# A change to a kernel

A Trainium2 kernel in raw Bass. Each change is traced through the code before it is run; then its result is given, and at the end why.

## The inputs

From the reference program:

~~~python
D_MODEL = 1024
BATCH = 1
SEQ = 2048
DEPTH = 1
DEC_BATCH = 8
DEC_SEQ = 16
PAST_LEN = 512
CHUNK = 64
HEAD_DIM = 64
N_FOX_HEADS = 8
FOX_WIDTH = N_FOX_HEADS * HEAD_DIM
SSM_CH_PER_GROUP = 16
SSM_GROUPS = 16
SSM_WIDTH = SSM_GROUPS * SSM_CH_PER_GROUP
SSM_STATE = 64
N_MEM_HEADS = 4
MEM_WIDTH = N_MEM_HEADS * HEAD_DIM
N_MEM = 256
MIX_WIDTH = FOX_WIDTH + SSM_WIDTH + MEM_WIDTH
Q_BLOCK = 128
EPS = 1e-6
IN_SIZES = (FOX_WIDTH, FOX_WIDTH, FOX_WIDTH, FOX_WIDTH, N_FOX_HEADS, SSM_WIDTH, SSM_WIDTH, MEM_WIDTH, MEM_WIDTH)
IN_COLS = 4 * FOX_WIDTH + N_FOX_HEADS + 2 * SSM_WIDTH + 2 * MEM_WIDTH
kernel_name = "hybrid_fox_s5_memory_stream_step"
~~~

The reference program's inputs, by name, type and shape:

~~~text
x_prompt: float32 [1, 2048, 1024]
x_sample: float32 [8, 16, 1024]
mem_prompt: float32 [1, 256, 1024]
cache_fox_k: float32 [1, 8, 512, 8, 64]
cache_fox_v: float32 [1, 8, 512, 8, 64]
cache_fox_logf: float32 [1, 8, 512, 8]
state_ssm_re: float32 [1, 8, 16, 64]
state_ssm_im: float32 [1, 8, 16, 64]
cache_mem_k: float32 [1, 8, 256, 4, 64]
cache_mem_v: float32 [1, 8, 256, 4, 64]
norm_g: float32 [1, 1024]
w_in: float32 [1, 1024, 3080]
b_forget: float32 [1, 8]
fox_q_norm: float32 [1, 64]
fox_k_norm: float32 [1, 64]
ssm_a_re: float32 [1, 16, 64]
ssm_a_im: float32 [1, 16, 64]
ssm_log_dt: float32 [1, 16]
ssm_b_re: float32 [1, 16, 64, 16]
ssm_b_im: float32 [1, 16, 64, 16]
ssm_c_re: float32 [1, 16, 16, 64]
ssm_c_im: float32 [1, 16, 16, 64]
ssm_d: float32 [1, 16, 16]
w_glu: float32 [1, 256, 256]
b_glu: float32 [1, 256]
mem_norm: float32 [1, 1024]
w_mem_kv: float32 [1, 1024, 512]
mem_q_norm: float32 [1, 64]
mem_k_norm: float32 [1, 64]
w_out: float32 [1, 1024, 1024]
~~~

## The kernel

This version passes the check below. Parts that the changes do not touch are left out, as marked.

~~~python
from contextlib import ExitStack
import numpy as np
import concourse.bass as bass
from concourse import mybir
P = 128
D_MODEL = 1024
KC = D_MODEL // P
SEQ = 2048
DEC_BATCH = 8
DEC_SEQ = 16
TOKENS = SEQ + DEC_BATCH * DEC_SEQ
TILES = TOKENS // P
PROMPT_TILES = SEQ // P
PAST = 512
HD = 64
FOX_HEADS = 8
FOX = FOX_HEADS * HD
GROUPS = 16
CH = 16
SSM = GROUPS * CH
STATE = 64
MEM_HEADS = 4
MEM = MEM_HEADS * HD
N_MEM = 256
EPS = 1e-6
MASKED = -1e30
C_FQ, C_FK, C_FV, C_FG = 0, FOX, 2 * FOX, 3 * FOX
C_FF = 4 * FOX
C_SU = C_FF + FOX_HEADS
C_SG = C_SU + SSM
C_MQ = C_SG + SSM
C_MG = C_MQ + MEM
C_END = C_MG + MEM
# ... lines 34 to 36 left out
ALU = mybir.AluOpType
ACT = mybir.ActivationFunctionType
AX = mybir.AxisListType
class Place:
    def __init__(self, nc, stack, prefix):
        self.nc, self.stack, self.prefix, self.sems = nc, stack, prefix, []
        stack.callback(self.clear)
    def clear(self):
        if self.sems:
            self.nc.clear_and_free_semaphores(self.sems)
            self.nc.all_engine_barrier()
    def sb(self, name, shape, dt=F32):
        return self.stack.enter_context(self.nc.sbuf_tensor(f"{self.prefix}_{name}", shape, dt))
    def ps(self, name, shape, dt=F32):
        return self.stack.enter_context(self.nc.psum_tensor(f"{self.prefix}_{name}", shape, dt))
    def sem(self, name):
        self.sems.append(self.nc.alloc_semaphore(name=f"{self.prefix}_{name}"))
        return self.sems[-1]
def fl(ap):
    return ap.bitcast(F32)
def hold(eng, sem, value, s_held):
    eng.wait_ge(sem, value)
    eng.sem_inc(s_held, 1)
# ... lines 60 to 79 left out
    def __init__(self, kind, n, nat=None, last=None, gain=None, scale=1.0, scratch=None, bias=None):
        self.kind, self.n, self.nat, self.last = kind, n, nat, last
        self.gain, self.scale, self.scratch, self.bias = gain, scale, scratch, bias
        self.heads = n // HD
def project(nc, K, name, sources, w_runs, w_dram, gain_dram, groups, schedule, banks_turned):
# ... lines 85 to 88 left out
    KT = banks_turned
    with ExitStack() as stack:
        a = Place(nc, stack, name)
        wh, wl = a.sb("wh", [P, KC, ncols], F32R), a.sb("wl", [P, KC, ncols], F32R)
        RAW = 3
# ... lines 94 to 154 left out
        def rows(t):
            if isinstance(t, int) and t >= sources[0][1]:
                return sources[1][0]
            return sources[0][0][bass.ts(t, P), :]
        def tiles(eng, body):
            for t in range(2):
                body(t, t)
            if looped:
                with eng.Fori(1, looped // 2) as i:
                    for u in range(2):
                        body(i * 2 + u, u)
            for t in range(max(looped, 2), ntiles):
                body(t, t % 2)
        def last_tile(t):
            return isinstance(t, int) and t == ntiles - 1
        def bank(t, k):
            return k % 2 if KT % 2 == 0 else (t * KT + k) % 2
        def turned_pieces(g):
            return [p for p in groups[g] if p.kind in ("heads", "turned")]
        block = stack.enter_context(nc.Block())
        @block.sync
        def _(sp):
# ... lines 177 to 197 left out
            def body(t, u):
# ... lines 199 to 202 left out
                for step in schedule:
                    if step[0] == "G":
                        for p in groups[step[1]]:
                            if p.nat:
                                sp.wait_ge(p.s_stage, t + 1)
                                sp.dma_start(p.nat(t), p.stage[:, u, :]).then_inc(p.s_out[u], 16)
                            if p.last is not None and last_tile(t):
                                sp.wait_ge(p.s_stage, t + 1)
                                sp.dma_start(p.last, p.stage[:, u, :]).then_inc(p.s_out[u], 16)
# ... lines 212 to 228 left out
        def _(pe):
            def turn_x(t, u):
                pe.wait_ge(s_x[u], (t - u) * 8 + 16)
                pe.wait_ge(s_xtl, t * 2)
                for h in range(2):
                    for c in range(4):
                        at = (4 * h + c) * P
                        last = nc.tensor.transpose(xt_ps[h][:, c, :], x[:, u, at:at + P], K.ident[:, :])
                    last.then_inc(s_xt, 1)
            def products_as_weights_come():
                for c in range(KC):
                    pe.wait_ge(s_wl, c + 1)
                    at = 0
                    for g, pieces in enumerate(groups):
                        n = sum(p.n for p in pieces)
                        for k, (xs, ws) in enumerate(((xth, wh), (xtl, wh), (xth, wl))):
                            last = nc.tensor.matmul(g_ps[g][:, 0:n], xs[:, 0, c, :], ws[:, c, at:at + n],
                                                    start=(c == 0 and k == 0), stop=(c == KC - 1 and k == 2))
                        if c == KC - 1:
                            last.then_inc(s_g[g], 1)
                        at += n
            first_product = next(step for step in schedule if step[0] == "G")
            def body(t, u):
                for step in schedule:
                    if step[0] == "X" and not last_tile(t):
                        turn_x(t + 1, 1 - u)
                    if step[0] == "G":
# ... lines 256 to 258 left out
                        pe.wait_ge(s_xtl, (t + 1) * 2)
                        if isinstance(t, int) and t == 0:
                            if step == first_product:
                                products_as_weights_come()
# ... lines 263 to 265 left out
                        for c in range(KC):
                            for k, (xs, ws) in enumerate(((xth, wh), (xtl, wh), (xth, wl))):
                                last = nc.tensor.matmul(g_ps[g][:, 0:n], xs[:, u, c, :], ws[:, c, at:at + n],
                                                        start=(c == 0 and k == 0), stop=(c == KC - 1 and k == 2))
                        last.then_inc(s_g[g], 1)
                    if step[0] == "T":
# ... lines 272 to 292 left out
        def _(act):
            act.sem_inc(s_tev, 1)
            def split_x(t, u):
                for h in range(2):
                    act.wait_ge(s_xt, t * 2 + h + 1)
                    nc.scalar.activation(xth[:, u, 4 * h:4 * h + 4, :], xt_ps[h][:, :, :], ACT.Copy).then_inc(s_xth, 1)
                act.wait_ge(s_x[u], (t - u) * 8 + 16)
                act.wait_ge(s_ssq, t)
                nc.scalar.activation(squares[:, :], x[:, u, :], ACT.Square, accum_out=ssq[:, u:u + 1]).then_inc(s_ssq, 1)
# ... lines 302 to 306 left out
            def body(t, u):
                for step in schedule:
                    if step[0] == "X" and not last_tile(t):
                        split_x(t + 1, 1 - u)
                    if step[0] == "G":
# ... lines 312 to 360 left out
        def _(dve):
            def split_x(t, u):
                for h in range(2):
                    dve.wait_ge(s_xth, t * 2 + h + 1)
                    nc.vector.tensor_tensor(xtl[:, u, 4 * h:4 * h + 4, :], xt_ps[h][:, :, :],
                                            fl(xth[:, u, 4 * h:4 * h + 4, :]), ALU.subtract).then_inc(s_xtl, 1)
# ... lines 367 to 392 left out
            def body(t, u):
                for step in schedule:
                    if step[0] == "X" and not last_tile(t):
                        split_x(t + 1, 1 - u)
                    if step[0] == "H":
# ... lines 398 to 438 left out
        def _(pool):
            heads = [p for ps in groups for p in ps if p.kind == "heads"]
            per_tile = 2 + 2 * len(heads)
            def row_rms(t, u, base):
                hold(pool, s_ssq, t + 1, s_held_pool)
                nc.gpsimd.tensor_scalar(var[:, 0:1], ssq[:, u:u + 1], 1.0 / D_MODEL, EPS, ALU.mult,
                                        ALU.add).then_inc(s_pool, 1)
                pool.wait_ge(s_pool, base + 1)
                nc.gpsimd.tensor_tensor(rstd[:, u:u + 1], var[:, 0:1], K.neghalf[:, 0:1], ALU.pow).then_inc(s_pool, 1)
                hold(pool, s_pool, base + 2, s_held_pool)
                nc.gpsimd.tensor_scalar(half[:, u:u + 1], rstd[:, u:u + 1], 0.5, None, ALU.mult).then_inc(s_rstd, 1)
            def body(t, u):
                n = 0
                for step in schedule:
                    base = t * per_tile + 2 + n
                    if step[0] == "X" and not last_tile(t):
                        for s in sum(dve_reads, []):
                            pool.wait_ge(s, t)
# ... lines 457 to 476 left out
def decay_phase(nc, K, D):
    NG = TILES * FOX_HEADS
    with ExitStack() as stack:
# ... lines 480 to 493 left out
        C = FOX_HEADS
        NS = DEC_BATCH * C
# ... lines 496 to 516 left out
        def _(pool):
            nc.gpsimd.memset(ones[:, :], 1.0).then_inc(s_ones, 1)
        @block.scalar
        def _(act):
            act.wait_ge(s_abs, 1)
            nc.scalar.activation(e[:, :], ab[:, :], ACT.Exp, scale=-1.0).then_inc(s_e, 1)
            act.wait_ge(s_e, 1)
            nc.scalar.activation(ab[:, :], e[:, :], ACT.Ln, bias=K.one[:, 0:1]).then_inc(s_ln, 1)
            act.wait_ge(s_sum, 1)
            nc.scalar.activation(hi[:, :], csum[:, :], ACT.Copy).then_inc(s_hi, 1)
# ... lines 527 to 549 left out
        def _(pe):
            pe.wait_ge(s_lf, 1)
            for i in range(4):
                for j in range(4):
                    last = nc.tensor.transpose(ps[i][0:C, j, :], lf[:, (4 * i + j) * C:(4 * i + j + 1) * C],
                                               K.ident[:, :])
                last.then_inc(s_t, 1)
            pe.wait_ge(s_cache, 16 * (PAST // P))
            for k in range(PAST // P):
                last = nc.tensor.transpose(ps[4][0:NS, k, :], cache[:, k, :, :].rearrange("p b h -> p (b h)"),
                                           K.ident[:, :])
            last.then_inc(s_t, 1)
def ssm_phase(nc, K, D, I, O):
    L = 16
    PAIRS = GROUPS // 2
    NB = SEQ // L
    NBS = NB + DEC_BATCH
    J = TOKENS // 8
    PAD = 7 * CH
    LEVELS = NB.bit_length() - 1
    NS = PAIRS * DEC_BATCH
# ... lines 571 to 573 left out
    ROUND = 12582912.0
    RE, IM = 0, 1
    with ExitStack() as stack:
# ... lines 577 to 600 left out
        before = a.sb("before", [P, 2, PAIRS, NBS])
# ... lines 602 to 611 left out
        NA, NLOAD = 2 + 2, 1 + 2 + 2 * PAIRS + 1 + 2 * PAIRS + 2
        CHUNK = GROUPS // 4 * J
        block = stack.enter_context(nc.Block())
        def ys(k):
            return u[:, 4 * k:4 * k + 4, :].rearrange("p g j -> p (g j)")
        @block.sync
        def _(sp):
            def load(dst, src, sem=None):
                sp.dma_start(dst, src).then_inc(sem or s_load, 16)
# ... lines 621 to 698 left out
        def _(dve):
            steps = [0]
            def do(ins):
                steps[0] += 1
                ins.then_inc(s_dve, 1)
                dve.wait_ge(s_dve, steps[0])
            V = nc.vector
            def mul(o, x, y):
                do(V.tensor_tensor(o, x, y, ALU.mult))
            def cmul(o_re, o_im, x_re, x_im, y_re, y_im, p, q):
                mul(p, x_re, y_re)
                mul(q, x_im, y_im)
                do(V.tensor_tensor(o_re, p, q, ALU.subtract))
                mul(p, x_re, y_im)
                mul(q, x_im, y_re)
                do(V.tensor_tensor(o_im, p, q, ALU.add))
# ... lines 715 to 743 left out
            def by_pair(x):
                return x.rearrange("p (g q) -> p g q", g=PAIRS)
# ... lines 746 to 850 left out
        def _(pe):
            T = nc.tensor
            pe.wait_ge(s_load, 16 * NLOAD)
            for k in range(2):
                last = T.transpose(ps[7][:, k * P:(k + 1) * P], craw[:, k, :], K.ident[:, :])
            last.then_inc(s_ct, 1)
            for k in range(2):
                last = T.transpose(ps[6][:, k * NS:(k + 1) * NS], hraw[:, k, :], K.ident[0:NS, 0:NS])
            last.then_inc(s_h0, 1)
            pe.wait_ge(s_wb, 1)
            for g in range(PAIRS):
                if g >= 2:
                    pe.wait_ge(s_mats, g - 1)
                for b in range(2):
                    for r in (RE, IM):
                        at = (2 * b + r) * P
                        last = T.transpose(ps[g % 2][:, at:at + P],
                                           wb[:, r, g, 8 * b:8 * b + 8, :].rearrange("p s q -> p (s q)"), K.ident[:, :])
                last.then_inc(s_wbt, 1)
            pe.wait_ge(s_bc, 1)
            for k in range(PAIRS):
                if k >= 2:
                    pe.wait_ge(s_kread, 2 * (k - 1))
                for r in range(2):
                    rows = slice(r * STATE, (r + 1) * STATE)
                    for c in (RE, IM):
                        last = T.matmul(ps[2 + 2 * r + k % 2][0:CH, 0:L * CH], bbar[rows, c, k, :],
                                        ca[rows, c, k, 0:L, :].rearrange("p t q -> p (t q)"),
                                        start=c == RE, stop=c == IM)
                last.then_inc(s_kern, 1)
            pe.wait_ge(s_kread, 2 * PAIRS)
            pe.wait_ge(s_uin, 16 * 8)
            pe.wait_ge(s_mats, PAIRS)
            for g in range(PAIRS):
                if g >= 2:
                    pe.wait_ge(s_dread, g - 1)
                for r in range(2):
                    for c in (RE, IM):
                        for b in range(2):
                            last = T.matmul(ps[2 + g % 2][r * STATE:(r + 1) * STATE, c * NBS:(c + 1) * NBS],
                                            wbt[:, g, b, c, r * STATE:(r + 1) * STATE],
                                            u[:, 2 * g + r, :].rearrange("p (c b) -> p b c", b=2)[:, b, :],
                                            start=b == 0, stop=b == 1)
                last.then_inc(s_drive, 1)
            pe.wait_ge(s_toep, 16 * 8)
            pe.wait_ge(s_before, 1)
            for g in range(GROUPS):
                if g >= 4:
                    pe.wait_ge(s_yread, g - 3)
                rows = slice(g % 2 * STATE, (g % 2 + 1) * STATE)
                halves = u[:, g, :].rearrange("p (c b) -> p b c", b=2)
                for b in range(2):
                    out = ps[g % 4][:, b * NBS:(b + 1) * NBS]
                    for k in range(b + 1):
                        T.matmul(out, toep[:, g, (b - k) * P:(b - k + 1) * P], halves[:, k, :], start=k == 0, stop=False)
                    for c in (RE, IM):
                        last = T.matmul(out, ca[rows, c, g // 2, 1 + 8 * b:9 + 8 * b, :].rearrange("p t q -> p (t q)"),
                                        before[rows, c, g // 2, :], start=False, stop=c == IM)
                last.then_inc(s_y, 1)
            for k in range(2):
                T.transpose(ps[4][0:PAIRS, k * P:(k + 1) * P], end_p[:, k, :], K.ident[:, :])
                last = T.transpose(ps[5][0:NS, k * P:(k + 1) * P], end_s[:, k, :], K.ident[:, :])
            last.then_inc(s_ends, 1)
            pe.wait_ge(s_yt, 16 * 2)
            for n in range(16):
                m, s = n // 8, n % 8
                if n >= 2:
                    pe.wait_ge(s_gtanh, n - 1)
                for c in range(2):
                    last = T.matmul(ps[n % 2][:, 0:J], wglu[:, c, m * P:(m + 1) * P], K.su[:, c, s, :],
                                    start=c == 0, stop=c == 1)
                last.then_inc(s_glu, 1)
class Block512:
    def __init__(self, h, kind, b, out):
        self.h, self.kind, self.b, self.out = h, kind, b, out
        fox = kind == "fox"
        self.key_blocks = 4 * (b + 1) if fox else N_MEM // P
        self.groups = []
        for r in range(4):
            keys = (4 * b + r + 1) * P if fox else N_MEM
            self.groups += [(r, k0, min(512, keys - k0)) for k0 in range(0, keys, 512)]
        self.tops = len(self.groups) // 4
    def first_query(self, k):
        return max(0, k - 4 * self.b) * P if self.kind == "fox" else 0
    def diagonal(self, k):
        return self.kind == "fox" and k >= 4 * self.b
LEAD = 4
LAG = 1
def attention_schedule(blocks):
    steps = [(s, k) for s, b in enumerate(blocks) for k in range(b.key_blocks)]
    start = [steps.index((s, 0)) for s in range(len(blocks))]
    todo = [(s, n) for s, b in enumerate(blocks) for n in range(len(b.groups))]
    width = [blocks[s].groups[n][2] for s, n in todo]
    total = [sum(len(b.groups) for b in blocks[:s + 1]) for s in range(len(blocks))]
    order, done, rows = [], 0, 0
    def maximum():
        nonlocal done
        s, n = todo[done]
        order.append(("max", s, n))
        done += 1
    def turn_rows():
        nonlocal rows
        while rows < len(blocks) and total[rows] <= done:
            order.append(("row", rows))
            rows += 1
    def value(v):
        if steps[v][1] == 0 and steps[v][0] % (len(blocks) // 2) == 0:
            order.append(("split", steps[v][0]))
        order.append(("value",) + steps[v])
        if v + 1 == len(steps) or steps[v + 1][1] == 0:
            order.append(("copy", steps[v][0]))
        if v and steps[v][1] == 0:
            order.append(("turn", steps[v][0] - 1))
    while done < total[0]:
        maximum()
    turn_rows()
    for g in range(2):
        order.append(("keys",) + steps[g])
    order.append(("low",) + steps[0])
    debt = 0
    for g in range(len(steps)):
        debt += max((sum(width[done:total[s]]) - debt) / (max(start[s] - LEAD, g) - g + 1)
                    for s in range(len(blocks))) if done < len(todo) else 0
        ready = rows < len(blocks) and total[rows] <= done
        if ready and g + 2 < len(steps) and steps[g + 2][0] == rows and steps[g + 2][1] == 0:
            turn_rows()
            ready = False
        if g + 2 < len(steps):
            order.append(("keys",) + steps[g + 2])
        if ready:
            turn_rows()
        must = max([total[s] for s in range(len(blocks)) if start[s] - LEAD <= g], default=0)
        while done < len(todo) and (done < must or debt >= width[done]):
            debt = max(0, debt - width[done])
            maximum()
        if g - LAG >= 2 and steps[g - LAG - 1][1] == 0:
            order.append(("norm", steps[g - LAG - 2][0]))
        if g + 1 < len(steps):
            order.append(("low",) + steps[g + 1])
        if g >= LAG:
            value(g - LAG)
    for v in range(len(steps) - LAG, len(steps)):
        value(v)
    last = len(blocks) - 1
    return order + [("turn", last), ("norm", last)]
def prompt_attention(nc, K, D):
    NPAIR = FOX_HEADS // 2
    MQ = SEQ // 2
    PB = 8
    blocks = [Block512(h, kind, b, out) for h in range(2) for kind, b, out in
              (("fox", 0, 0), ("fox", 1, 1), ("mem", 0, 4), ("fox", 2, 2), ("mem", 1, 5), ("fox", 3, 3))]
    order = attention_schedule(blocks)
    BLOCKS, HALF = len(blocks), len(blocks) // 2
    numbers = {e: m for m, e in enumerate(e for e in order if e[0] in ("max", "row"))}
    NMAX = len(numbers)
    STEPS = sum(b.key_blocks for b in blocks)
    step0 = [sum(b.key_blocks for b in blocks[:s]) for s in range(BLOCKS)]
    assert NMAX % 2 == 0 and STEPS % PB == 0
    ROW_C, ROW_MAX = HD, 96
    with ExitStack() as stack:
        a = Place(nc, stack, "attn")
        qa = [a.sb(f"qa{h}", [P, SEQ], F32R) for h in range(2)]
        qb = [a.sb(f"qb{h}", [ROW_MAX + 1, SEQ], F32R) for h in range(2)]
        ka = [a.sb(f"ka{h}", [P, SEQ], F32R) for h in range(2)]
        kb = [a.sb(f"kb{h}", [ROW_MAX + 1, SEQ], F32R) for h in range(2)]
        v = [a.sb(f"v{h}", [P, PROMPT_TILES, HD + 1]) for h in range(2)]
        mqa = [a.sb(f"mqa{h}", [P, MQ], F32R) for h in range(2)]
        mqb = [a.sb(f"mqb{h}", [HD + 1, MQ], F32R) for h in range(2)]
        mka = [a.sb(f"mka{h}", [P, N_MEM], F32R) for h in range(2)]
        mkb = [a.sb(f"mkb{h}", [HD + 1, N_MEM], F32R) for h in range(2)]
        mv = [a.sb(f"mv{h}", [P, N_MEM // P, HD + 1]) for h in range(2)]
        vh, vl = ([a.sb(f"{k}{h}", [P, PROMPT_TILES, HD + 1], F32R) for h in range(2)] for k in ("vh", "vl"))
        mvh, mvl = ([a.sb(f"{k}{h}", [P, N_MEM // P, HD + 1], F32R) for h in range(2)] for k in ("mvh", "mvl"))
# ... lines 1024 to 1026 left out
        rden = a.sb("rden", [P, 2, 4])
        out = a.sb("out", [P, 2, HALF, 4, HD])
        turned = a.sb("turned", [HD + 1, 512])
        m_ps = [a.ps(f"sm{i}", [P, 512]) for i in range(2)]
# ... lines 1031 to 1040 left out
        LOADS, VLOADS, STORES, FILLS = 6, 7, 2, 6
        block = stack.enter_context(nc.Block())
        def own(i, n, each):
            return i * each + (max(n, 0) + 1)
        @block.sync
        def _(sp):
            with sp.Fori(0, NPAIR) as i:
                for h in range(2):
                    head = i * 2 + h
                    def load(dst, src):
                        sp.dma_start(dst, src).then_inc(s_load[h], 16)
                    def vload(dst, src):
                        sp.dma_start(dst, src).then_inc(s_vload[h], 16)
                    def row(x, lo, hi):
                        return x[bass.ds(head, 1), lo:hi, 0:SEQ].rearrange("o p t -> (o p) t")
                    def mem_row(x, lo, hi, at, n):
                        return x[bass.ds(i, 1), lo:hi, at:at + n].rearrange("o p t -> (o p) t")
                    sp.wait_ge(s_norm, i * BLOCKS + (1 + h * HALF))
                    load(fl(qa[h][:, :]), row(D.q, 0, P))
                    load(fl(ka[h][0:HD, :]), row(D.k, 0, HD))
# ... lines 1061 to 1073 left out
        def _(pe):
            for s in (s_keys, s_value, s_max, s_back):
                pe.sem_inc(s, 1)
            with pe.Fori(0, NPAIR) as i:
                for what, s, *n in order:
# ... lines 1079 to 1081 left out
                    if what == "max":
                        r, k0, width = b.groups[n[0]]
                        m = numbers[what, s, n[0]]
                        bank, q = m_ps[m % 2], slice(q0 + r * P, q0 + (r + 1) * P)
                        if n[0] == 0 and s % HALF == 0:
                            pe.wait_ge(s_fill[h], FILLS)
                            pe.wait_ge(s_load[h], (i + 1) * (16 * LOADS))
                        if n[0] == 0 and s % HALF == 2:
                            pe.wait_ge(s_vload[h], (i + 1) * (16 * VLOADS))
                        pe.wait_ge(s_top, own(i, m - 1, NMAX))
# ... lines 1092 to 1094 left out
                                nc.tensor.matmul(bank[:, width - P:width], K.identb[:, :], K.causal[:, :],
                                                 start=False, stop=False)
                            nc.tensor.matmul(bank[:, 0:width], qb[h][0:ROW_C + 2, q], kb[h][0:ROW_C + 2, k0:k0 + width],
                                             start=False, stop=True).then_inc(s_max, 1)
                        else:
                            nc.tensor.matmul(bank[:, 0:width], mqa[h][:, q], mka[h][:, 0:width], start=True, stop=False)
                            nc.tensor.matmul(bank[:, 0:width], mqb[h][0:HD, q], mkb[h][0:HD, 0:width],
                                             start=False, stop=True).then_inc(s_max, 1)
                    if what == "row":
                        m = numbers[what, s]
                        pe.wait_ge(s_negmax, own(i, s + 1, BLOCKS))
                        pe.wait_ge(s_top, own(i, m - 1, NMAX))
                        for r in range(4):
                            last = nc.tensor.transpose(m_ps[m % 2][0:1, r * P:(r + 1) * P], negmax[:, s % 2, r:r + 1],
                                                       K.ident[:, :])
                        last.then_inc(s_max, 1)
                    if what == "keys":
                        k, g = n[0], step0[s] + n[0]
                        at = b.first_query(k)
                        bank, keys, q = k_ps[g % 3], slice(k * P, (k + 1) * P), slice(q0 + at, q0 + 512)
                        if k == 0:
                            pe.wait_ge(s_top, own(i, numbers["row", s] + 1, NMAX))
                        pe.wait_ge(s_exp, own(i, 2 * (g - 2), 2 * STEPS))
                        if fox:
                            nc.tensor.matmul(bank[:, at:512], ka[h][:, keys], qa[h][:, q], start=True, stop=False)
                            if b.diagonal(k):
                                nc.tensor.matmul(bank[:, at:at + P], K.causal[:, :], K.identb[:, :], start=False, stop=False)
                            nc.tensor.matmul(bank[:, at:512], kb[h][:, keys], qb[h][:, q],
                                             start=False, stop=True).then_inc(s_keys, 1)
                        else:
                            nc.tensor.matmul(bank[:, :], mka[h][:, keys], mqa[h][:, q], start=True, stop=False)
                            nc.tensor.matmul(bank[:, :], mkb[h][:, keys], mqb[h][:, q],
                                             start=False, stop=True).then_inc(s_keys, 1)
                    if what == "value":
                        k, g = n[0], step0[s] + n[0]
                        pe.wait_ge(s_low, own(i, g + 1, STEPS))
                        if k == 0 and s % HALF == 0:
                            pe.wait_ge(s_vl, own(i, 2 * (h + 1), 4))
                        if k == 0:
                            pe.wait_ge(s_copy, own(i, s - 1, BLOCKS))
                        at = b.first_query(k)
                        hi, lo = (vh[h], vl[h]) if fox else (mvh[h], mvl[h])
                        for j, (vals, part) in enumerate(((hi, probs_h), (hi, probs_l), (lo, probs_h))):
                            last = nc.tensor.matmul(v_ps[s % 2][:, at:512], vals[:, k, :], part[:, g % PB, at:512],
                                                    start=(k == 0 and j == 0), stop=(k == b.key_blocks - 1 and j == 2))
                        last.then_inc(s_value, 1)
                    if what == "turn":
                        pe.wait_ge(s_copy, own(i, s + 1, BLOCKS))
                        pe.wait_ge(s_norm, own(i, s, BLOCKS) + HALF)
                        for r in range(4):
                            last = nc.tensor.transpose(o_ps[:, r, :], turned[:, r * P:(r + 1) * P], K.ident[0:HD + 1, 0:HD + 1])
                        last.then_inc(s_back, 1)
        @block.scalar
        def _(act):
            act.sem_inc(s_exp, 1)
            act.sem_inc(s_copy, 1)
            act.sem_inc(s_vh, 1)
            for h in range(2):
                act.sem_inc(s_store[h], 16 * STORES)
            with act.Fori(0, NPAIR) as i:
                def store(h):
                    head = i * 2 + h
                    act.wait_ge(s_norm, own(i, (h + 1) * HALF, BLOCKS) + HALF)
                    act.dma_start(D.fox[0:SEQ, bass.ds(head * HD, HD)].rearrange("(t p) d -> p t d", p=P),
                                  out[:, h, 0:4, :, :].rearrange("p b t d -> p (b t) d")).then_inc(s_store[h], 16)
                    act.dma_start(D.mem[h * MQ:(h + 1) * MQ, bass.ds(i * HD, HD)].rearrange("(t p) d -> p t d", p=P),
                                  out[:, h, 4:6, :, :].rearrange("p b t d -> p (b t) d")).then_inc(s_store[h], 16)
                for what, s, *n in order:
                    if what == "copy":
                        act.wait_ge(s_value, own(i, step0[s] + blocks[s].key_blocks, STEPS))
                        act.wait_ge(s_back, own(i, s, BLOCKS))
                        nc.scalar.activation(turned[:, :], v_ps[s % 2][:, :], ACT.Copy).then_inc(s_copy, 1)
                    if what == "split":
                        h = blocks[s].h
                        act.wait_ge(s_vload[h], (i + 1) * (16 * VLOADS))
                        nc.scalar.activation(vh[h][:, :, :], v[h][:, :, :], ACT.Copy).then_inc(s_vh, 1)
                        nc.scalar.activation(mvh[h][:, :, :], mv[h][:, :, :], ACT.Copy).then_inc(s_vh, 1)
                    if what != "keys":
                        continue
                    g, at = step0[s] + n[0], blocks[s].first_query(n[0])
                    act.wait_ge(s_keys, own(i, g + 1, STEPS))
                    act.wait_ge(s_low, own(i, g - PB + 1, STEPS))
                    nc.scalar.activation(probs[:, g % PB, at:512], k_ps[g % 3][:, at:512], ACT.Exp).then_inc(s_exp, 1)
                    act.wait_ge(s_value, own(i, g - PB + 1, STEPS))
                    nc.scalar.activation(probs_h[:, g % PB, at:512], k_ps[g % 3][:, at:512], ACT.Exp).then_inc(s_exp, 1)
                    if s == HALF + 1 and n[0] == 0:
                        store(0)
                store(1)
            for h in range(2):
                act.wait_ge(s_store[h], 16 * STORES * (1 + NPAIR))
        @block.gpsimd
        def _(pool):
            for h in range(2):
                nc.gpsimd.memset(fl(kb[h][ROW_C:ROW_MAX, :]), 0.0).then_inc(s_fill[h], 1)
                nc.gpsimd.memset(fl(kb[h][ROW_MAX:ROW_MAX + 1, :]), 1.0).then_inc(s_fill[h], 1)
                nc.gpsimd.memset(fl(mkb[h][HD:HD + 1, :]), 1.0).then_inc(s_fill[h], 1)
        @block.vector
        def _(dve):
            for h in range(2):
                nc.vector.memset(fl(qb[h][ROW_C:ROW_MAX, :]), 0.0).then_inc(s_zero, 1)
                dve.wait_ge(s_zero, h + 1)
                nc.vector.memset(fl(qb[h][ROW_C:ROW_C + 2, :]), 1.0).then_inc(s_fill[h], 1)
                nc.vector.memset(v[h][:, :, HD:HD + 1], 1.0).then_inc(s_fill[h], 1)
                nc.vector.memset(mv[h][:, :, HD:HD + 1], 1.0).then_inc(s_fill[h], 1)
            for s in (s_top, s_negmax, s_rden, s_vl, s_low):
                dve.sem_inc(s, 1)
            dve.sem_inc(s_norm, 1 + HALF)
            with dve.Fori(0, NPAIR) as i:
                for what, s, *n in order:
                    b = blocks[s]
                    if what == "max":
                        r, k0, width = b.groups[n[0]]
                        m = numbers[what, s, n[0]]
                        top = tops[:, s % 2, n[0]:n[0] + 1]
                        if n[0] == 0:
                            dve.wait_ge(s_negmax, own(i, s - 1, BLOCKS))
                        dve.wait_ge(s_max, own(i, m + 1, NMAX))
                        nc.vector.tensor_reduce(top, m_ps[m % 2][:, 0:width], AX.X, ALU.max).then_inc(s_top, 1)
                        if n[0] == len(b.groups) - 1:
                            dve.wait_ge(s_top, own(i, m + 1, NMAX))
                            if s >= 2:
                                dve.wait_ge(s_max, own(i, numbers["row", s - 2] + 1, NMAX))
                            nc.vector.tensor_reduce(negmax[:, s % 2, :],
                                                    tops[:, s % 2, 0:4 * b.tops].rearrange("p (r n) -> p r n", n=b.tops),
                                                    AX.X, ALU.max, negate=True).then_inc(s_negmax, 1)
                    if what == "split":
                        for j, (x, hi, lo) in enumerate(((v, vh, vl), (mv, mvh, mvl))):
                            dve.wait_ge(s_vh, own(i, 2 * b.h + j + 1, 4))
                            nc.vector.tensor_tensor(lo[b.h][:, :, :], x[b.h][:, :, :], fl(hi[b.h][:, :, :]),
                                                    ALU.subtract).then_inc(s_vl, 1)
                    if what == "low":
                        g, at = step0[s] + n[0], b.first_query(n[0])
                        dve.wait_ge(s_exp, own(i, 2 * g + 2, 2 * STEPS))
                        dve.wait_ge(s_value, own(i, g - PB + 1, STEPS))
                        nc.vector.tensor_tensor(probs_l[:, g % PB, at:512], probs[:, g % PB, at:512],
                                                fl(probs_h[:, g % PB, at:512]), ALU.subtract).then_inc(s_low, 1)
                    if what == "row":
                        m = numbers[what, s]
                        dve.wait_ge(s_max, own(i, m + 1, NMAX))
                        q = slice(b.b * 512, (b.b + 1) * 512)
                        row = qb[b.h][ROW_MAX:ROW_MAX + 1, q] if b.kind == "fox" else mqb[b.h][HD:HD + 1, q]
                        nc.vector.tensor_copy(row, m_ps[m % 2][0:1, :]).then_inc(s_top, 1)
                    if what == "norm":
                        dve.wait_ge(s_back, own(i, s + 1, BLOCKS))
                        dve.wait_ge(s_norm, own(i, s - 1, BLOCKS) + HALF)
                        nc.vector.reciprocal(rden[:, s % 2, :], o_ps[:, :, HD]).then_inc(s_rden, 1)
                        dve.wait_ge(s_rden, own(i, s + 1, BLOCKS))
                        if s % HALF == 0:
                            dve.wait_ge(s_store[b.h], (i + 1) * (16 * STORES))
                        nc.vector.tensor_tensor(out[:, b.h, b.out, :, :], o_ps[:, :, 0:HD],
                                                rden[:, s % 2, :, None].to_broadcast([P, 4, HD]), ALU.mult).then_inc(s_norm, 1)
def sample_attention(nc, K, D, w_out):
    B, T = DEC_BATCH, DEC_SEQ
    KT = PAST // P
    HP, MP = FOX_HEADS // 2, MEM_HEADS // 2
    MROWS = MEM_HEADS * T
    KEYS = PAST + T
    with ExitStack() as stack:
        a = Place(nc, stack, "smp")
        qn, kn, mqn = a.sb("qn", [P, FOX]), a.sb("kn", [P, FOX]), a.sb("mqn", [P, MEM])
        qt, knt, mqt = a.sb("qt", [P, HP, P]), a.sb("knt", [P, HP, P]), a.sb("mqt", [P, MP, P])
        qblk = [a.sb(f"qblk{u}", [P, 32 + HP * (P + 32)]) for u in range(2)]
        mqblk = [a.sb(f"mqblk{u}", [P, 32 + MP * (MROWS + 32)]) for u in range(2)]
        kc, vc = a.sb("kc", [P, 2, KT, FOX]), a.sb("vc", [P, 2, KT, FOX])
        mk, mv = a.sb("mk", [P, 2, N_MEM // P, MEM]), a.sb("mv", [P, 2, N_MEM // P, MEM])
        vn, dec = a.sb("vn", [P, 2, FOX]), a.sb("dec", [P, 2, KEYS])
        kt, mkt = a.sb("kt", [P, 2, HP, PAST]), a.sb("mkt", [P, 2, MP, N_MEM])
        sel, rep = a.sb("sel", [P, FOX_HEADS, T]), a.sb("rep", [P, FOX_HEADS, T], BF16)
        top, negmax, den, rden = (a.sb(k, [P, 2]) for k in ("top", "negmax", "den", "rden"))
        mneg, mden, mrden = (a.sb(k, [MROWS, 2]) for k in ("mneg", "mden", "mrden"))
        probs, mprobs = a.sb("probs", [P, KEYS]), a.sb("mprobs", [MROWS, N_MEM])
# ... lines 1266 to 1278 left out
        KLOADS, LOADS = 2, 4
        block = stack.enter_context(nc.Block())
        def streams(eng, body):
            for b in range(2):
                body(b, b, 0)
            with eng.Fori(1, B // 2 - 1) as i:
                for u in range(2):
                    body(i * 2 + u, u, i)
            for b in range(B - 2, B):
                body(b, b % 2, b // 2)
        def fills(b, u, i):
            return [(f, (5 * u + f) % 2, i * 5 + (5 * u + f) // 2) for f in range(5)]
# ... lines 1291 to 1300 left out
            def one_of(b):
                return slice(b, b + 1) if isinstance(b, int) else bass.ds(b, 1)
            def load_keys(b, u):
                sp.dma_start(kc[:, u, :, :], D.cache_k[one_of(b), :, :].rearrange("o (k p) c -> p (o k) c", p=P))\
                    .then_inc(s_kload[u], 16)
                sp.dma_start(mk[:, u, :, :], D.cache_mk[one_of(b), :, :].rearrange("o (k p) c -> p (o k) c", p=P))\
                    .then_inc(s_kload[u], 16)
            def load(b, u):
                def one(dst, src):
                    sp.dma_start(dst, src).then_inc(s_load[u], 16)
                bb = one_of(b)
                one(dec[0:FOX_HEADS, u, :], D.decay_s[bb, :, :].rearrange("o h c -> (o h) c"))
                one(vc[:, u, :, :], D.cache_v[bb, :, :].rearrange("o (k p) c -> p (o k) c", p=P))
                one(mv[:, u, :, :], D.cache_mv[bb, :, :].rearrange("o (k p) c -> p (o k) c", p=P))
                one(vn[0:T, u, :], D.o_v_s.rearrange("(b t) c -> b t c", t=T)[bb, :, :].rearrange("o t c -> (o t) c"))
# ... lines 1316 to 1320 left out
            def body(b, u, i):
                bb = one_of(b)
                if not isinstance(b, int) or b + 2 < B:
                    sp.wait_ge(s_turn, b * 5 + 5)
                    load_keys(b + 2, u)
                sp.wait_ge(s_out, b + 2)
                sp.dma_start(wide[bb, :, :].rearrange("o r c -> (o r) c"), out[:, u, :]).then_inc(s_store[u], 16)
                sp.wait_ge(s_mout, b + 2)
                sp.dma_start(mwide[bb, :, :].rearrange("o r c -> (o r) c"), mout[:, u, :]).then_inc(s_store[u], 16)
                if not isinstance(b, int) or b + 2 < B:
                    load(b + 2, u)
# ... lines 1332 to 1342 left out
        def _(pool):
            nc.gpsimd.memset(sel[:, :, :], 0.0).then_inc(s_sel, 1)
            nc.gpsimd.memset(rep[:, :, :], 0.0).then_inc(s_sel, 1)
            pool.wait_ge(s_sel, 2)
            nc.gpsimd.affine_select(out=sel[:, :, :], in_=sel[:, :, :], compare_op=ALU.not_equal, fill=1.0, base=0,
                                    pattern=[[-1, FOX_HEADS], [0, T]], channel_multiplier=1).then_inc(s_sel, 1)
            nc.gpsimd.affine_select(out=rep[:, :, :], in_=rep[:, :, :], compare_op=ALU.not_equal, fill=1.0, base=0,
                                    pattern=[[0, FOX_HEADS], [-1, T]], channel_multiplier=1).then_inc(s_sel, 1)
        @block.tensor
        def _(pe):
            X = nc.tensor
# ... lines 1354 to 1361 left out
            def turn_keys(b, u, i):
                pe.wait_ge(s_kload[u], (i + 1) * (16 * KLOADS))
                for f, bank, before in fills(b, u, i):
                    pe.wait_ge(s_read[bank], before + 1)
                    for j in range(4):
                        src = (kc[:, u, j, f * P:(f + 1) * P] if f < HP else mk[:, u, j % 2, (j // 2) * P:(j // 2 + 1) * P])
                        last = X.transpose(t_ps[bank][:, j * P:(j + 1) * P], src, K.ident[:, :])
                    last.then_inc(s_turn, 1)
# ... lines 1370 to 1423 left out
            def keys(b, u, i):
                for f, bank, before in fills(b, u, i):
                    if bank == 1:
                        act.wait_ge(s_turn, b * 5 + (f + 1))
                        dst = kt[:, u, f, :] if f < HP else mkt[:, u, :, :].rearrange("p h k -> p (h k)")
                        nc.scalar.activation(dst, t_ps[1][:, :], ACT.Copy).then_inc(s_read[1], 1)
# ... lines 1430 to 1452 left out
        def _(dve):
            V = nc.vector
# ... lines 1455 to 1465 left out
            def keys(b, u, i):
                for f, bank, before in fills(b, u, i):
                    if bank == 0:
                        dve.wait_ge(s_turn, b * 5 + (f + 1))
                        dst = kt[:, u, f, :] if f < HP else mkt[:, u, :, :].rearrange("p h k -> p (h k)")
                        V.tensor_copy(dst, t_ps[0][:, :]).then_inc(s_read[0], 1)
            def blocks(b, u):
                for r in range(2):
                    rows = slice(r * HD, (r + 1) * HD)
                    V.tensor_copy(qblk[u][rows, r * T:r * T + HP * (P + 32)].rearrange("p (h w) -> p h w", h=HP)[:, :, 0:T],
                                  qt[rows, :, bass.ts(b, T)])
                    last = V.tensor_copy(mqblk[u][rows, r * T:r * T + MP * (MROWS + 32)]
                                         .rearrange("p (h w) -> p h w", h=MP)[:, :, 0:T], mqt[rows, :, bass.ts(b, T)])
                last.then_inc(s_blk, 1)
# ... lines 1480 to 1507 left out
def output_phase(nc, K, D):
    KF, KS = FOX // P, SSM // P
    with ExitStack() as stack:
# ... lines 1511 to 1522 left out
        LOADS = 5
        block = stack.enter_context(nc.Block())
        PARTS = ((0, 4), (6, 8), (4, 6))
        def tiles(eng, body):
            for t in range(2):
                body(t, t)
            with eng.Fori(1, PROMPT_TILES // 2 - 1) as i:
                for u in range(2):
                    body(i * 2 + u, u)
            for t in range(PROMPT_TILES - 2, TILES):
                body(t, t % 2)
        def rows(array, sample, t):
            if isinstance(t, int) and t == PROMPT_TILES:
                return sample
            return array[bass.ts(t, P), :]
        @block.sync
        def _(sp):
            def load(t, u):
                def one(dst, src):
                    sp.dma_start(dst, src).then_inc(s_in[u], 16)
                one(fox[:, u, 0, :], D.fox[bass.ts(t, P), :])
                one(fox[:, u, 1, :], D.fox_gate[bass.ts(t, P), :])
                one(mem[:, u, 0, :], D.mem[bass.ts(t, P), :])
                one(mem[:, u, 1, :], D.mem_gate[bass.ts(t, P), :])
                one(ssm[:, u, :, :], D.ssm[:, bass.ts(t, P)].rearrange("(c p) t -> p c t", p=P))
            def load_x(t, u):
                sp.dma_start(x[:, u, :], rows(D.x, D.xs, t)).then_inc(s_xin[u], 16)
# ... lines 1550 to 1554 left out
            def body(t, u):
                more = not isinstance(t, int) or t + 2 < TILES
                if more:
                    sp.wait_ge(s_ml, t * 3 + 3)
                    load(t + 2, u)
                for h in range(2):
                    sp.wait_ge(s_y[h], t + 1)
                sp.dma_start(rows(D.y, D.ys, t), y[:, u, :]).then_inc(s_store[u], 16)
                if more:
                    load_x(t + 2, u)
# ... lines 1565 to 1568 left out
        def _(pool):
            def body(t, u):
                pool.wait_ge(s_in[u], (t - u) * (8 * LOADS) + 16 * LOADS)
                pool.wait_ge(s_xt, t * 2 + 2)
                nc.gpsimd.tensor_tensor(mix[:, u, 0:FOX], fox[:, u, 0, :], fox[:, u, 1, :], ALU.mult).then_inc(s_mix, 1)
                nc.gpsimd.tensor_tensor(mix[:, u, FOX:], mem[:, u, 0, :], mem[:, u, 1, :], ALU.mult).then_inc(s_mix, 1)
            tiles(pool, body)
        @block.tensor
        def _(pe):
            pe.sem_inc(s_xt, 4)
            def turn(t, u):
                pe.wait_ge(s_mix, t * 2 + 2)
                pe.wait_ge(s_ml, t * 3)
                for h, n in ((0, KF), (1, MEM // P)):
                    for c in range(n):
                        at = h * FOX + c * P
                        last = nc.tensor.transpose(xt_ps[h][:, c, :], mix[:, u, at:at + P], K.ident[:, :])
                    last.then_inc(s_xt, 1)
            def body(t, u):
                for h in range(2):
                    if h == 1 and not (isinstance(t, int) and t == TILES - 1):
                        turn(t + 1, 1 - u)
                    pe.wait_ge(s_ml, t * 3 + 3)
                    pe.wait_ge(s_y[h], t)
                    for c in range(KC):
                        for k, (ms, ws) in enumerate(((mh, K.w_hi), (ml, K.w_hi), (mh, K.w_lo))):
                            last = nc.tensor.matmul(y_ps[h][:, :], ms[:, u, c, :], ws[:, c, h * 512:(h + 1) * 512],
                                                    start=(c == 0 and k == 0), stop=(c == KC - 1 and k == 2))
                    last.then_inc(s_g[h], 1)
            turn(0, 0)
            tiles(pe, body)
        @block.scalar
        def _(act):
            def split(t, u):
                for k, (lo, hi) in enumerate(PARTS):
                    if k < 2:
                        act.wait_ge(s_xt, t * 2 + k + 5)
                        src = xt_ps[k][:, 0:hi - lo, :]
                    else:
                        act.wait_ge(s_in[u], (t - u) * (8 * LOADS) + 16 * LOADS)
                        src = ssm[:, u, :, :]
                    nc.scalar.activation(mh[:, u, lo:hi, :], src, ACT.Copy).then_inc(s_mh, 1)
            def body(t, u):
                if not (isinstance(t, int) and t == TILES - 1):
                    split(t + 1, 1 - u)
            split(0, 0)
            tiles(act, body)
        @block.vector
        def _(dve):
            def split(t, u):
                for k, (lo, hi) in enumerate(PARTS):
                    dve.wait_ge(s_mh, t * 3 + (k + 1))
                    src = xt_ps[k][:, 0:hi - lo, :] if k < 2 else ssm[:, u, :, :]
                    nc.vector.tensor_tensor(ml[:, u, lo:hi, :], src, fl(mh[:, u, lo:hi, :]), ALU.subtract).then_inc(s_ml, 1)
            def body(t, u):
                for h in range(2):
                    if h == 1 and not (isinstance(t, int) and t == TILES - 1):
                        split(t + 1, 1 - u)
                    dve.wait_ge(s_g[h], t + 1)
                    if h == 0:
                        dve.wait_ge(s_store[u], (t - u) * 8 + 16)
                        dve.wait_ge(s_xin[u], (t - u) * 8 + 16)
                    cols = slice(h * 512, (h + 1) * 512)
                    nc.vector.tensor_tensor(y[:, u, cols], y_ps[h][:, :], x[:, u, cols], ALU.add).then_inc(s_y[h], 1)
# ... lines 1633 to 1636 left out
def build(nc, I, O):
    K, D = Names(), Names()
    with ExitStack() as stack:
        a = Place(nc, stack, "all")
        def scratch(name, shape):
            return nc.dram_tensor("scratch_" + name, shape, F32).ap()
# ... lines 1643 to 1669 left out
        def tile_rows(prompt, sample=None):
            def rows(t):
                if sample is not None and isinstance(t, int) and t == PROMPT_TILES:
                    return sample
                return prompt[bass.ts(t, P), :]
            return rows
# ... lines 1676 to 1709 left out
_INS = ["x_prompt", "x_sample", "mem_prompt", "cache_fox_k", "cache_fox_v", "cache_fox_logf",
# ... lines 1711 to 1714 left out
_OUTS = [("y_prompt", (1, SEQ, D_MODEL)), ("y_sample", (DEC_BATCH, DEC_SEQ, D_MODEL)),
# ... lines 1716 to 1723 left out
def kernel(**inputs):
    import concourse.bacc as bacc
    from concourse.bass_utils import run_bass_kernel_spmd
    nc = bacc.Bacc("TRN2", target_bir_lowering=False, num_devices=1)
    arrays = {f"in_{n}": np.ascontiguousarray(inputs[n]) for n in _INS}
    ins = {n: nc.dram_tensor(f"in_{n}", arrays[f"in_{n}"].shape, F32, kind="ExternalInput").ap() for n in _INS}
    outs = {n: nc.dram_tensor(f"out_{n}", shape, F32, kind="ExternalOutput").ap() for n, shape in _OUTS}
    build(nc, ins, outs)
    r = run_bass_kernel_spmd(nc, [arrays], core_ids=[0])
    return tuple(r.results[0][f"out_{n}"] for n, _ in _OUTS)
~~~

## The check

Each version is built for the chip and then run in the instruction-level simulator with its race detector on. The run must end, and the outputs must be finite and agree with the reference within bounds. A version can fail by a data race, a semaphore race, a deadlock, NaN or inf, wrong values, a read of memory that it has not written, or a refusal by the build. The simulator fills memory that was never written with NaN and refuses most reads of bytes that still belong to an earlier tile.

## Change 1, to the kernel above

~~~diff
--- before.py
+++ after.py
@@ -934,8 +934,8 @@
         return max(0, k - 4 * self.b) * P if self.kind == "fox" else 0
     def diagonal(self, k):
         return self.kind == "fox" and k >= 4 * self.b
-LEAD = 4
-LAG = 1
+LEAD = 5
+LAG = 2
 def attention_schedule(blocks):
     steps = [(s, k) for s, b in enumerate(blocks) for k in range(b.key_blocks)]
     start = [steps.index((s, 0)) for s in range(len(blocks))]
~~~

### Trace

1. The diff has one hunk with two constants. `LEAD` goes from 4 to 5, which moves the deadlines for `("max", ...)` entries, so it touches `tops`, `negmax`, `m_ps`, `s_max`, `s_top` and `s_negmax`. `LAG` goes from 1 to 2, which moves `value`, `split`, `copy`, `turn` and `norm` one trip later against `keys` and `low`. That touches `probs*`, `v_ps`, `turned`, `o_ps`, `vh`/`vl`, `out` and `s_value`, `s_vh`, `s_vl`, `s_copy`, `s_back`, `s_norm`. No shape changes.

2. Step numbers. Key blocks per half are 4, 8, 2, 12, 2, 16, a sum of 44, so `STEPS` = 88. Block starts are 0, 4, 12, 14, 26, 28, 44, 48, 56, 58, 70, 72. The entry counts do not depend on either constant, so `NMAX % 2 == 0 and STEPS % PB == 0` is as before.

3. LEAD: is every row ready before its keys? Block 1 has `max(-1, 0) - 0 + 1` = 1, so all its maxima fall in trip 0. Row 1 is emitted in trip 1, and keys (1,0) in trip 2. Later blocks have their maxima done by `start - 5`, with the row by the next trip and keys at `start - 2`. Could `negmax` of block s precede row s-2? That needs block s-2 to end and blocks s-1 and s to be finished in one trip. Forced deadlines are at least 2 trips apart, and near block 3 the debt is about 6400/9 = 711 columns a trip, so this does not arise there. The DVE wait on `numbers["row", s - 2] + 1` guards the bytes.

4. LAG and the probability ring of `PB = 8`. Keys G are in trip G-2. The second exp waits for value G-8, now in trip G-6, which is earlier. For G = 8, value 0 is in trip 2 and keys 8 in trip 6. Low G, in trip G-1, also waits for value G-8. Both are satisfied. Score bank `g % 3` is guarded by `s_exp` at `2 * (g - 2)`, which does not involve values.

5. Norm position: the condition is now `steps[g - 3][1] == 0`, with block `steps[g - 4][0]`. Value g-3 and its turn were emitted in the previous trip, so norm s follows turn s. Turn s waits for norm s-1. At a two-step mem block starting at B, norm of the block before it is in trip B+3 and the mem block's turn is in trip B+4. This order holds.

6. Does anything else in the Activation stream sit at a position tied to keys rather than values? Yes:
`if s == HALF + 1 and n[0] == 0: store(0)`.
This fires after the exps of (7,0), step 48, emitted as keys at the start of trip 46. `store(0)` waits for `s_norm` at `own(0, 6, 12) + 6` = 13. The semaphore starts at 7, so six norms, blocks 0 to 5, must finish.

7. Norm 5 is in trip 47, since g - 3 = 44. DVE waits there for `s_back` at `own(0, 6)` = 7, which starts at 1, so turns 0 to 5 are required. Turn 5 is appended by `value(44)`, after the value entry of (6,0), in trip 46. On PE, turn 5 stands behind the matmuls of value (6,0).

8. What does value (6,0) wait for? With k = 0 and `s % HALF == 0`, h = 1:
`pe.wait_ge(s_vl, own(i, 2 * (h + 1), 4))`, which is 5 for i = 0.
`s_vl` starts at 1 and split 0 adds 2, giving 3. The other 2 come from split 6 on DVE, which waits for `s_vh` at 4, then 5. After split 0, `s_vh` is 3, and only Activation's split 6 raises it further.

9. Where is split 6 in the Activation stream? `value(44)` appends it, in trip 46, after `order.append(("keys",) + steps[48])` of the same trip. So Activation reaches `store(0)` before split 6. With `LAG = 1`, split 6, value (6,0) and turn 5 were all in trip 45, before keys 48. Only norm 5 came later, on DVE, and DVE did not depend on Activation passing the store.

10. The ring is closed. Activation is held in `store(0)` for norm 5. DVE is held for `vh` of split 6, and even past that norm 5 needs turn 5. PE is held in value (6,0) for `s_vl` 5, so turn 5 is not issued. Each engine's block issues its waits in program order, so no engine can jump its wait. The omitted lines of this phase are mostly setup and loads. The three increments needed are in printed blocks, and the printed initial values fix the counts.

11. Remaining places: `copy` 5 belongs to value 43, trip 45, ahead of keys 48, so it is not part of the ring. `store(1)` comes after all entries and is harmless. The v_ps reuse wait on copy s-2 is in order.

12. The decisive finding is the cycle of steps 6 to 10, met in the first trip of the head-pair loop on every schedule. No earlier race or unwritten read was found: the moved accesses keep their waits. Forecast: the kernel stops in prompt attention with Activation, DVE and PE waiting on each other.

Verdict before the run: it deadlocks (chance of passing: 3 in 100).

### Result

The version deadlocked.

~~~text
DeadlockException: Deadlock detected!
simulate(): machine quiescent with 6 timeline(s) still parked — deadlock:
  Core 0: DVE waits for ACT, ACT waits for DVE.
  The program has branches, so an instruction said to be still to come may never run.
  Core 0: DVE is stuck at I-9071 (TensorTensor, kernel.py:1223): attn_values_hi (Sem113) is 3 and must be >= 4. ACT I-7598 (Activation, kernel.py:1170) adds 1 on each pass of its loop, and ACT is stuck in that loop at I-11693; 3 more instructions would add to it.
  Core 0: ACT is stuck at I-11693 (FusedRegOps, just before kernel.py:1158): attn_norm (Sem112) is 12 and must be >= 13. DVE I-8511 (TensorTensor, kernel.py:1244) adds 1 on each pass of its loop, and DVE is stuck in that loop at I-9071; 11 more instructions would add to it.
  Core 0: PE is stuck at I-6865 (EventSemaphore, just before kernel.py:1138): attn_values_lo (Sem114) is 3 and must be >= 5. DVE I-8432 (TensorTensor, kernel.py:1223) adds 1 on each pass of its loop, and DVE is stuck in that loop at I-9071; 3 more instructions would add to it.
  Core 0: PL is stuck at I-9533 (EventSemaphore, just before kernel.py:46): barrier_Pool_Activation_PE_DVE_SP_gather (Sem96) is 0 and must be >= 4. ACT I-9524 (Drain) would add 1, but comes 183 instructions after I-11693, where ACT is stuck; 23 more instructions would add to it.
  ... the rest is left out
~~~

## Trying a fix

Steps 6 to 10 found this fault: DVE holds split 6 at `s_vh` 3 of 4, Activation holds `store(0)` at `s_norm` 12 of 13, and PE holds value (6,0) at `s_vl` 3 of 5. The store must follow the schedule's `norm` 5, whatever `LAG` is.

~~~diff
--- before.py
+++ after.py
@@ -1170,4 +1170,6 @@
                         nc.scalar.activation(vh[h][:, :, :], v[h][:, :, :], ACT.Copy).then_inc(s_vh, 1)
                         nc.scalar.activation(mvh[h][:, :, :], mv[h][:, :, :], ACT.Copy).then_inc(s_vh, 1)
+                    if what == "norm" and s == HALF - 1:
+                        store(0)
                     if what != "keys":
                         continue
@@ -1178,6 +1180,4 @@
                     act.wait_ge(s_value, own(i, g - PB + 1, STEPS))
                     nc.scalar.activation(probs_h[:, g % PB, at:512], k_ps[g % 3][:, at:512], ACT.Exp).then_inc(s_exp, 1)
-                    if s == HALF + 1 and n[0] == 0:
-                        store(0)
                 store(1)
             for h in range(2):
~~~

Activation now reaches `store(0)` at norm 5 in trip 47, behind split 6 of trip 46 and the exps of step 49. DVE's norm 5 then needs only turn 5, whose copy and value inputs are already issued. Both constants stay, and each head pair still stores once per half, so the `s_store` counts hold. The remaining risk is a later fault hidden by the deadlock, perhaps in omitted load waits; the printed ring and bank waits recount cleanly, so it weighs little. Chance of passing: 93 in 100.

The patched version passed the check.

The pass confirms that with `store(0)` at the schedule's norm 5 the ring is gone, with `LEAD = 5` and `LAG = 2` both kept. The patched version was not run on a chip. It cures the fault and adds no wait; it only places the store behind split 6 and the exps of step 49. The try asked too much in saying that the store must follow the schedule's norm 5: in the first kernel it stood ahead of norm 5 in trip 46 and the check passed. On Activation it has to follow split 6. Testing `n[0] == LAG - 1` under `s == HALF + 1` would put it in the same trip, but that form was not run.

## Why change 1 failed

The deciding rule comes from the code: each engine meets its own waits in program order, so a wait must not stand ahead of work on the same engine that it depends on. In the first kernel, `LAG = 1` put split 6 and turn 5 ahead of the store. `LEAD` has no part in the ring. The semaphore waits are the kernel's own, so a chip would hang too.

The trace in hindsight. The forecast was right. Steps 6 to 9 decided it, by comparing the keys-tied store with the value-tied split in trip 46, and their counts match the message.

Step 10 rests partly on left-out lines, when it calls the omitted lines of the phase mostly setup and loads; the message's lines for DVE, ACT and PE bear out its ring. The failing run stopped in the first pass and could not settle the clearance of `LEAD` in step 3. The patched version keeps `LEAD = 5` and `LAG = 2` and passed, which bears out that clearance and the order in steps 4 and 5.

To carry over. When a software-pipeline lag changes, look on each engine for actions placed by another stage's step, such as a store fired on a keys step, and check that every wait in them can be met without work that the same engine now issues later.
